# A change to a kernel

A Trainium2 kernel in raw Bass. Each change is traced through the code before it is run; then its result is given, and at the end why.

## The inputs

From the reference program:

~~~python
D_MODEL = 1024
BATCH = 1
SEQ = 256
DEPTH = 2
DN_ALPHA = (2.0 * DEPTH) ** 0.25
DN_BETA = (8.0 * DEPTH) ** -0.25
LN_EPS = 1e-5
RWKV_WIDTH = D_MODEL // 2
RWKV_HEAD = 64
RWKV_HEADS = RWKV_WIDTH // RWKV_HEAD
RWKV_W_RANK = 64
RWKV_A_RANK = 64
RWKV_G_RANK = 128
RWKV_GN_EPS = 1e-5 * RWKV_HEAD
RWKV_COLS = 3 * RWKV_WIDTH + RWKV_W_RANK + RWKV_A_RANK + RWKV_G_RANK
MLSTM_WIDTH = D_MODEL // 2
MLSTM_HEAD = 128
MLSTM_HEADS = MLSTM_WIDTH // MLSTM_HEAD
MLSTM_CONV = 4
MLSTM_CHUNK = 64
MLSTM_COLS = 4 * MLSTM_WIDTH + 2 * MLSTM_HEADS
FOX_HEAD = 64
FOX_HEADS = D_MODEL // FOX_HEAD
FOX_WIDTH = FOX_HEADS * FOX_HEAD
FOX_QBLOCK = 128
FOX_COLS = 4 * FOX_WIDTH + FOX_HEADS
PEER_HEADS = 8
PEER_NKEYS = 128
PEER_EXPERTS = PEER_NKEYS * PEER_NKEYS
PEER_TOPK = 16
PEER_DKEY = 256
PEER_DHALF = PEER_DKEY // 2
PEER_TOKBLOCK = 128
kernel_name = 'hybrid_rwkv7_mlstm_fox_peer'
~~~

The reference program's inputs, by name, type and shape:

~~~text
x: float32 [1, 256, 1024]
l0_w_in: float32 [1024, 3848]
l0_rwkv_mu: float32 [1792]
l0_rwkv_w0: float32 [512]
l0_rwkv_w_up: float32 [64, 512]
l0_rwkv_a0: float32 [512]
l0_rwkv_a_up: float32 [64, 512]
l0_rwkv_g_up: float32 [128, 512]
l0_rwkv_k_k: float32 [512]
l0_rwkv_k_a: float32 [512]
l0_rwkv_r_k: float32 [8, 64]
l0_rwkv_ln_g: float32 [8, 64]
l0_rwkv_ln_b: float32 [8, 64]
l0_mlstm_conv_w: float32 [4, 1024]
l0_mlstm_conv_b: float32 [1024]
l0_mlstm_ig_b: float32 [4]
l0_mlstm_fg_b: float32 [4]
l0_mlstm_hn_g: float32 [4, 128]
l0_mlstm_hn_b: float32 [4, 128]
l0_w_out: float32 [1024, 1024]
l0_ln1_g: float32 [1024]
l0_ln1_b: float32 [1024]
l0_peer_wq: float32 [1024, 2048]
l0_peer_k1: float32 [8, 128, 128]
l0_peer_k2: float32 [8, 128, 128]
l0_peer_u: float32 [16384, 1024]
l0_peer_v: float32 [16384, 1024]
l0_ln2_g: float32 [1024]
l0_ln2_b: float32 [1024]
l1_w_in: float32 [1024, 4112]
l1_fox_qn_g: float32 [16, 64]
l1_fox_kn_g: float32 [16, 64]
l1_fox_f_b: float32 [16]
l1_w_out: float32 [1024, 1024]
l1_ln1_g: float32 [1024]
l1_ln1_b: float32 [1024]
l1_peer_wq: float32 [1024, 2048]
l1_peer_k1: float32 [8, 128, 128]
l1_peer_k2: float32 [8, 128, 128]
l1_peer_u: float32 [16384, 1024]
l1_peer_v: float32 [16384, 1024]
l1_ln2_g: float32 [1024]
l1_ln2_b: float32 [1024]
~~~

## The kernel

This version passes the check below. Parts that the changes do not touch are left out, as marked.

~~~python
from contextlib import ExitStack
import concourse.bass as bass
from concourse import mybir
F32 = mybir.dt.float32
U32 = mybir.dt.uint32
ALU = mybir.AluOpType
ACT = mybir.ActivationFunctionType
AX_X = mybir.AxisListType.X
P = 128
D = 1024
SEQ = 256
NB = SEQ // P
# ... lines 13 to 18 left out
CH = 64
# ... lines 20 to 22 left out
MH, MN = 4, 128
LEVELS = [2, 4, 8, 16, 32]
GATE_COLS = 32 + MH
# ... lines 26 to 60 left out
def row_orders():
    pe, dve = {}, {}
    for n in range(2 * NB):
        for s in range(SLOTS):
            rows = dve if on_vector(n, s) else pe
            rows[(n, s)] = len(rows)
    return pe, dve
PE_ROW, DVE_ROW = row_orders()
def rows_before(rows, n):
    return sum(1 for m, _ in rows if m < n)
# ... lines 71 to 76 left out
BIG = 3.0e38
# ... lines 78 to 81 left out
def parameter_rows():
    rows, at = {}, 0
    for name, n in (("mu", RWKV_COLS // P), ("w0", RT), ("a0", RT), ("k_k", RT), ("k_a", RT), ("r_k", RT),
                    ("ln_g", RT), ("ln_b", RT), ("conv_w", 4 * 8), ("conv_b", 8), ("hn_g", MH), ("hn_b", MH),
                    ("qn_g", 8), ("kn_g", 8)):
        rows[name] = (at, n)
        at += n
    return rows, at
# ... lines 90 to 95 left out
            order.append(("att_turn", STEPS * b + s - 1))
        if s >= 2 and (s - 2) % 4 == 3:
            order.append(("att_out", 2 * b + (s - 2) // 4))
    return order
NORMS = [(0, 0), (0, 1), (1, 0), (2, 0), (1, 1), (2, 1), (3, 0), (3, 1)]
NORM_LOADS = [sum(NORMS[i][0] != NORMS[i - 1][0] for i in range(1, e + 1)) + 1 for e in range(len(NORMS))]
def bank_plan():
    plan = [("rwkv_in", 14), ("lora_w", 2), ("lora_a", 2), ("lora_g", 2), ("kk_norm", 2),
            ("conv_in", 8), ("bonus", 2), ("token_turn", 6), ("scores", 16), ("ab", 4), ("gates_in", 1), ("v_in", 2)]
# ... lines 105 to 111 stand in the diff
    plan += [("seq_x", 1), ("h_turn", 1), ("seq_u", 1), ("seq_y", 1), ("mix_out", 2)]
    plan += [("x_turn", 2), ("peer_q", 1), ("y_turn", 1), ("peer_s", 1), ("mix_out", 2)]
    plan += [("x_turn", 2), ("peer_q", 2), ("peer_s", 1), ("experts", 2)]
    for h in range(1, EH):
        plan += [("peer_q", 1)] * (h < EH - 1) + [("peer_s", 1)]
    for b in range(NB):
        plan += [("experts", 2), ("x_turn", 2), ("fox_f", 1), ("fox_qk", 4), ("fox_v", 2), ("fox_og", 2), ("fox_rms", 4)]
        plan += [(name, 1) for name, _ in attention_plan(b)]
        plan += [("o_turn", 2), ("mix_out", 2), ("x_turn", 2)] + [("peer_q", 1), ("peer_s", 1)] * GROUPS
    plan += [("experts", 2)]
    return plan
def build(nc, T, out):
    ROWS, NROWS = parameter_rows()
    ctx = ExitStack()
    with ctx:
# ... lines 127 to 129 left out
        def S(name):
            if name not in sems:
                sems[name] = ctx.enter_context(nc.semaphore(name))
            return sems[name]
# ... lines 134 to 160 left out
        def claim(pe, name, k):
            if former[(name, k)]:
                before, i = former[(name, k)]
                pe.wait_ge(S(before + "_taken"), i + 1)
            return bank(name, k)
# ... lines 166 to 199 left out
        def cut(at, n):
            assert at + n <= ARENA, (at, n)
            return A[:, at:at + n]
# ... lines 203 to 228 left out
        borrowed = {LAST_OUT: cut(28160, KT * STRIP), query_strip: cut(0, KT * STRIP)}
# ... lines 230 to 241 left out
        R = cut(0, 14 * SEQ)
        r_all, k_all, v_all = cut(0, 1024), cut(1024, 1024), cut(2048, 1024)
        xwa, xg = cut(3072, SEQ), cut(3328, SEQ)
        waup, gup = cut(3584, RW), cut(4096, RW)
        mq_all, mk_all, mo_all = (cut(at, 1024) for at in (4608, 5632, 7680))
        AR = cut(8704, 2048).rearrange("p (t b two n) -> p t b two n", t=RT, b=NB, two=2)
        beta_all, kappa_all, g_all, bonus_all = (cut(10752 + 1024 * i, 1024) for i in range(4))
        v_tok = cut(14848, 1024).rearrange("p (b c) -> p b c", b=NB)
        beta_tok = cut(0, 1024).rearrange("p (b c) -> p b c", b=NB)
        kappa_tok = cut(1024, 1024).rearrange("p (b c) -> p b c", b=NB)
        y_tok = cut(2048, 1024)
        SC = cut(15872, 8192).rearrange("p (u f n) -> p u f n", u=16, f=4)
# ... lines 254 to 260 stand in the diff
        conv_sig = lambda t: cut(33312 + 1024 * t, 1024)
        states = [cut(at, RT * RN).rearrange("p (t n) -> p t n", t=RT) for at in (35872, 30208)]
        h_tok = mq_all
        yT = cut(10752, 2048).rearrange("p (k n) -> p k n", k=KT)
        mr = sb("mrows", [P, 6, SEQ])
        pend = sb("pend", [P, RT, NCH])
        gcol = sb("gcol", [P, 4 * MH])
        stat = sb("stat", [P, 4, 16])
        ring = [cut(2 * D * place, 2 * D) for place in RING_PLACES]
        behind = lambda at, n: cut(RING * 2 * D + at, n)
# ... lines 271 to 302 left out
        fz, fl, fc = mr[:, 0, 0:P], mr[:, 0, P:SEQ], mr[:, 1, :]
        amin, asum, arec = mr[:, 3, 0:32], mr[:, 3, 32:64], mr[:, 3, 64:96]
        class Steps:
            def __init__(self, eng, name):
                self.eng, self.sem, self.n = eng, S(name), 0
            def then(self, ins):
                ins.then_inc(self.sem, 1)
                self.n += 1
            def settle(self):
                self.eng.wait_ge(self.sem, self.n)
# ... lines 313 to 366 left out
        def _(pool):
            st = Steps(pool, "pool_step")
            st.then(pool.memset(ident[:], 1.0))
            st.settle()
            pool.affine_select(out=ident[:], in_=ident[:], compare_op=ALU.is_equal, fill=0.0, base=0, pattern=[[1, P]],
                               channel_multiplier=-1).then_inc(S("ident_ready"), 1)
            for t, v in ((pair_ones, 1.0), (ones, 1.0), (masks, 1.0),
                         (early, 1.0), (causal_ts, 0.0), (cexp, 1.0)):
                st.then(pool.memset(t[:], v))
            st.then(pool.memset(vaug, 1.0))
            st.settle()
# ... lines 378 to 437 left out
        def _(pe):
            mm, tp = nc.tensor.matmul, nc.tensor.transpose
            filled, nth = [0], {}
            def done(ins, name):
                assert fills[(name, nth.get(name, 0))] == filled[0] + 1
                nth[name] = nth.get(name, 0) + 1
                filled[0] += 1
                ins.then_inc(S("banks_filled"), 1)
            def turn_x(first, b):
                for half in range(2):
                    ps = claim(pe, "x_turn", first + half).rearrange("p (k n) -> p k n", k=4)
# ... lines 449 to 452 left out
            def project(ps, w, c0, cols, tok=slice(0, SEQ)):
                for k in range(KT):
                    last = mm(ps, w[:, k, c0:c0 + cols], xT[:, k, tok], start=(k == 0), stop=(k == KT - 1))
                return last
            def mixer0():
                pe.wait_ge(S("xT_loaded"), 16)
                def value_strip(t):
                    w = next_strip(pe)
                    ps = claim(pe, "v_in", t)
                    for b in range(NB):
                        for k in range(KT):
                            last = mm(ps[:, b * STRIP:(b + 1) * STRIP], xT[:, k, b * P:(b + 1) * P], w[:, k, :],
                                      start=(k == 0), stop=(k == KT - 1))
                    done(last, "v_in")
                def two_tiles_a_strip(name, n):
                    for t in range(n):
                        if t % 2 == 0:
                            w = next_strip(pe)
                        done(project(claim(pe, name, t)[:, 0:SEQ], w, P * (t % 2), P), name)
# ... lines 472 to 476 left out
                for name, lo, hi, up, low in (("lora_w", 0, 64, waup, xwa), ("lora_a", 64, 128, waup, xwa),
                                              ("lora_g", 0, 128, gup, xg)):
                    for half in range(2):
                        ps = claim(pe, name, half)
                        for q in range(2):
                            t = 2 * half + q
                            last = mm(ps[:, q * SEQ:(q + 1) * SEQ], up[lo:hi, t * P:(t + 1) * P], low[lo:hi, :],
                                      start=True, stop=True)
                        done(last, name)
                def head_sums(name, ready):
                    pe.wait_ge(S("head_products"), ready)
                    for half in range(2):
                        done(mm(claim(pe, name, half), pair_ones[:], tmp[:, half * 512:(half + 1) * 512],
# ... lines 490 to 494 left out
                for i, src in enumerate((v_all, beta_all, kappa_all)):
                    for b in range(NB):
                        ps = claim(pe, "token_turn", NB * i + b).rearrange("p (t n) -> p t n", t=RT)
# ... lines 498 to 500 left out
                for u in range(16):
                    b, h = UNITS[u]
                    t, lo = h // 2, 64 * (h % 2)
                    ps = claim(pe, "scores", u)
                    ar = AR[lo:lo + 64, t, b, :, :].rearrange("p two n -> p (two n)")
                    c = t * SEQ + b * P
                    mm(ps[:, 0:256], beta_all[lo:lo + 64, c:c + P], ar, start=True, stop=True)
                    done(mm(ps[:, 256:512], kappa_all[lo:lo + 64, c:c + P], ar, start=True, stop=True), "scores")
                for g in range(4):
                    ps = claim(pe, "ab", g).rearrange("p (u n) -> p u n", u=4)
                    for q in range(4):
# ... lines 512 to 515 left out
                        last = mm(ps[:, q, :], AR[lo:lo + 64, t, b, 0, :], beta_all[lo:lo + 64, c:c + P],
# ... lines 517 to 519 left out
                ps = claim(pe, "gates_in", 0)
# ... lines 521 to 523 left out
                for i, m in enumerate(LEVELS):
                    last_level = m == LEVELS[-1]
                    for g in range(4):
                        pe.wait_ge(S("merge_ready"), 4 * i + g + 1)
                        ps = claim(pe, "inv_t", 4 * i + g)[:, 0:4 * CH].rearrange("p (u n) -> p u n", u=4)
                        for q in range(4):
                            last = mm(ps[:, q, :], LM[:, 4 * g + q, :], DC[:, 0, 4 * g + q, :], start=True, stop=True)
                        done(last, "inv_t")
                    for g in range(4):
                        pe.wait_ge(S("inv_t_taken"), 4 * i + g + 1)
                        pe.wait_ge(S("d_copied"), 4 * (i - 1) + g + 3 if i else 2)
                        ps = claim(pe, "inv_d", 4 * i + g).rearrange("p (two u n) -> p two u n", two=2, u=4)
                        for q in range(4):
                            u = 4 * g + q
                            if not last_level:
# ... lines 539 to 550 stand in the diff
                        c = (2 * i + b) * MH
                        last = tp(ps[:, c:c + MH], mr[0:MH, row, b * P:(b + 1) * P], ident[0:MH, 0:MH])
                done(last, "mrow_turn")
                for i in range(2):
                    ps = claim(pe, "mx_row", i)
                    for q in range(2):
                        h = 2 * i + q
# ... lines 558 to 563 stand in the diff
                        ps = claim(pe, "hnum", 2 * b + i).rearrange("p (q n) -> p q n", q=2)
                        for q in range(2):
                            h = 2 * i + q
                            for s in range(b + 1):
                                c = b * P if s == 0 else SEQ
                                last = mm(ps[:, q, 0:MN + 1], scT[:, h, c:c + P], vaug[:, s, h, 0:MN + 1],
                                          start=(s == 0), stop=(s == b))
                        done(last, "hnum")
                def turn_heads(name, src, b, sem):
                    pe.wait_ge(S(sem), b + 1)
                    ps = claim(pe, name, b).rearrange("p (t n) -> p t n", t=RT)
# ... lines 575 to 578 left out
                def gate_half(t, q):
                    if q == 0:
                        gate_strips[t] = next_strip(pe)
                    ps = claim(pe, "o_in", t)
# ... lines 583 to 585 left out
                def chunk_x(c):
                    if c:
                        pe.wait_ge(S("state_ready"), c)
                    chunk_rows(c, claim(pe, "seq_x", c), 0, [(2, v_tok[:, c // 2, :])], "seq_x")
                def chunk_u(c):
                    b, rows = c // 2, slice(CH * (c % 2), CH * (c % 2) + CH)
                    ps = claim(pe, "seq_u", c)
                    pe.wait_ge(S("seq_x_taken"), c + 1)
                    for h in range(RH):
                        last = mm(ps[rows, h * RN:(h + 1) * RN], DT[rows, UNIT[(b, h)], rows],
                                  seq_x[rows, h * RN:(h + 1) * RN], start=True, stop=True)
                    done(last, "seq_u")
                def chunk_state(c):
                    b, rows = c // 2, slice(CH * (c % 2), CH * (c % 2) + CH)
                    pe.wait_ge(S("seq_u_taken"), c + 1)
                    if c < NCH - 1:
                        ps = claim(pe, "seq_s", c).rearrange("p (t n) -> p t n", n=RN)
                        for h in range(RH):
                            t, hp = h // 2, 64 * (h % 2)
                            cols = slice(h * RN, (h + 1) * RN)
                            mm(ps[hp:hp + 64, t, :], kappa_tok[rows, b, cols], v_tok[rows, b, cols], start=True, stop=False)
                            last = mm(ps[hp:hp + 64, t, :], beta_tok[rows, b, cols], seq_u[rows, cols], start=False, stop=True)
                        done(last, "seq_s")
                def chunk_y(c):
                    chunk_rows(c, claim(pe, "seq_y", c), 1, [(3, v_tok[:, c // 2, :]), (1, seq_u)], "seq_y")
# ... lines 611 to 628 left out
                def project_out(b, tiles, ks, first, end):
                    for i in tiles:
                        ps = claim(pe, "mix_out", 2 * b + i)
                        for q in range(2):
                            for k in ks:
                                last = mm(ps[:, q * STRIP:(q + 1) * STRIP], yT[:, k, b * P:(b + 1) * P],
# ... lines 635 to 664 left out
            def chunk_rows(c, ps, which, products, name):
                b, lo = c // 2, CH * (c % 2)
                rows = slice(lo, lo + CH)
                def on_state(h, start, stop):
                    hp = 64 * (h % 2)
                    return mm(ps[rows, h * RN:(h + 1) * RN], AR[hp:hp + 64, h // 2, b, which, rows],
# ... lines 671 to 673 left out
                for h in range(RH):
# ... lines 675 to 678 left out
                    for i, (f, rhs) in enumerate(products):
                        last = mm(ps[rows, h * RN:(h + 1) * RN], SC[rows, UNIT[(b, h)], f, rows],
# ... lines 681 to 768 left out
            def mixer1(b, ex):
# ... lines 770 to 789 left out
                for s in range(STEPS + 2):
# ... lines 791 to 800 left out
                    if 1 <= s < STEPS + 1:
                        u = STEPS * b + s - 1
                        pe.wait_ge(S("exped"), 2 * u + 2)
                        ps = claim(pe, "att_turn", u)[:, 0:2 * w].rearrange("p (q s n) -> p q s n", q=2, n=P)
# ... lines 805 to 808 left out
                    if s >= 2:
                        u = STEPS * b + s - 2
                        pe.wait_ge(S("att_turn_taken"), u + 1)
                        if (s - 2) % 4 == 0:
                            out_ps = claim(pe, "att_out", u // 4)
                        for q in range(2):
                            h = 2 * (s - 2) + q
                            c = (h % EH) * FN
                            for k in range(b + 1):
                                last = mm(out_ps[:, c:c + FN], probT[:, u % 2, q, k, :], fv[:, k, h * FN:(h + 1) * FN],
# ... lines 819 to 821 left out
            def mixer1_tail(b, ex):
                for half in range(2):
                    pe.wait_ge(S("att_out_taken"), 2 * b + half + 1)
                    ps = claim(pe, "o_turn", 2 * b + half).rearrange("p (k n) -> p k n", k=4)
# ... lines 826 to 838 left out
                for g in range(GROUPS):
# ... lines 840 to 842 left out
                    ps = claim(pe, "peer_s", k).rearrange("p (q n) -> p q n", q=4)
# ... lines 844 to 859 left out
        def _(act):
            st = Steps(act, "scalar_step")
            af = nc.scalar.activation
# ... lines 863 to 866 left out
            ZERO, ONE, EPS_LN, EPS_RWKV, EPS_FOX = (cexp[:, i:i + 1] for i in range(5))
            def root(ready, n, ap, bias, scale, sem):
                act.wait_ge(S(ready), n)
                af(ap, ap, ACT.Sqrt, bias=bias, scale=scale).then_inc(S(sem), 1)
# ... lines 871 to 877 left out
            def mixer0():
# ... lines 879 to 881 left out
                for t in range(14):
                    ps = full(act, "rwkv_in", t)[:, 0:SEQ]
                    af(R[:, t * SEQ:(t + 1) * SEQ], ps, ACT.Identity, bias=ZERO, scale=one_mu[:, t:t + 1]
                       ).then_inc(S("rwkv_scaled"), 1)
                act.wait_ge(S("rwkv_in_taken"), 14)
                af(xg, xg, ACT.Sigmoid)
                af(xwa[0:64, :], xwa[0:64, :], ACT.Tanh).then_inc(S("lora_squashed"), 1)
                for name, dst, bias in (("lora_w", logw, "w0"), ("lora_a", a_all, "a0")):
                    for half in range(2):
                        ps = full(act, name, half)
                        for q in range(2):
                            t = 2 * half + q
                            last = af(dst[:, t * SEQ:(t + 1) * SEQ], ps[:, q * SEQ:(q + 1) * SEQ], ACT.Sigmoid,
                                      bias=par(bias, t), scale=1.0)
# ... lines 896 to 898 left out
                for half in range(2):
                    taken(af(tmp[:, half * 512:(half + 1) * 512], full(act, "kk_norm", half), ACT.Sqrt, bias=ZERO), "kk_norm")
                act.wait_ge(S("cum_ready"), 1)
                af(pfull, cumw, ACT.Exp)
                af(pinv, cumw, ACT.Exp, scale=-1.0)
                act.wait_ge(S("cum_ready"), 2)
                af(pprev, pprev, ACT.Exp).then_inc(S("decays"), 1)
                for t in range(8):
                    ps = full(act, "conv_in", t)[:, 0:SEQ]
                    dst = cut(4608 + t * SEQ, SEQ)
                    af(dst, ps, ACT.Identity, bias=par("conv_b", t), scale=par("conv_w", 24 + t)).then_inc(S("conv_scaled"), 1)
                for i, dst in enumerate((v_tok, beta_tok, kappa_tok)):
                    for b in range(NB):
                        taken(copy(dst[:, b, :], full(act, "token_turn", NB * i + b)), "token_turn")
                act.wait_ge(S("conv_in_taken"), 8)
                for t in range(2):
                    af(conv_sig(t), cut(4608 + t * 1024, 1024), ACT.Sigmoid).then_inc(S("conv_sigmoid"), 1)
# ... lines 916 to 930 stand in the diff
                    ps = full(act, "v_in", t)
                    for b in range(NB):
# ... lines 933 to 940 stand in the diff
                        ps = full(act, "inv_t", 4 * i + g)[:, 0:4 * CH].rearrange("p (u n) -> p u n", u=4)
                        for at in (0, CH):
                            copy(Tm[at:at + CH, us, at:at + CH], ps[at:at + CH])
                        taken(copy(Tc[:, us, :], ps), "inv_t")
                    if i + 1 < len(LEVELS):
                        for g in range(4):
# ... lines 947 to 952 stand in the diff
                def turned(name, b):
                    half, g, bias = {"y_turn": (0, "ln_g", "ln_b"), "h_turn": (1, "hn_g", "hn_b")}[name]
                    ps = full(act, name, b)
                    for t in range(RT):
                        last = af(yT[:, 4 * half + t, b * P:(b + 1) * P], ps[:, t * P:(t + 1) * P], ACT.Identity,
                                  bias=par(bias, t), scale=par(g, t))
                    taken(last, name)
                def take_gate(t):
                    taken(af(mo_all[:, t * 512:(t + 1) * 512], full(act, "o_in", t), ACT.Sigmoid), "o_in")
                def take_seq_x(c):
                    rows = slice(CH * (c % 2), CH * (c % 2) + CH)
                    taken(copy(seq_x[rows, :], full(act, "seq_x", c)[rows, :]), "seq_x")
                def take_seq_u(c):
                    rows = slice(CH * (c % 2), CH * (c % 2) + CH)
                    taken(af(seq_u[rows, :], full(act, "seq_u", c)[rows, :], ACT.Copy, scale=-1.0), "seq_u")
                def h_root(n, b):
                    root("head_var", n, stat[:, 1, b * MH:(b + 1) * MH], EPS_LN, 1.0 / MN, "head_std")
# ... lines 970 to 1030 left out
            class Weights:
                def __init__(self, n):
                    self.n, self.b, self.done = n, n % NB, 0
                def pair(self, p):
                    n, two = self.n, (2 * p, 2 * p + 1)
                    act.wait_ge(S("dots_done"), SLOTS * n + 2 * p + 2)
                    af(ga[:, self.b, 2 * p:2 * p + 2], hid[:, self.b, 2 * p:2 * p + 2], ACT.Gelu).then_inc(S("gelued"), 1)
                    act.wait_ge(S("gates_ready"), gates_before(n, 2 * p // TOPK))
                    act.wait_ge(S("gelued"), NPAIRS * n + p + 1)
                    for s in two:
                        w = ga[:, self.b, s:s + 1]
                        af(w, w, ACT.Copy, scale=gate[:, self.b, s:s + 1]).then_inc(S("weights"), 1)
                    for s in two:
# ... lines 1044 to 1049 left out
                        af(diag[k % DIAGS], ident[:], ACT.Copy, scale=ga[:, self.b, s:s + 1]
# ... lines 1051 to 1065 left out
            def gate_exp(n, h0, h1):
# ... lines 1067 to 1069 left out
                af(x, x, ACT.Exp).then_inc(S("gate_exp"), 1)
            def mixer1(b, ex):
# ... lines 1072 to 1082 left out
                for i in range(4):
                    strip_step(2 * i)
                    ps = wide(full(act, "fox_qk", 4 * b + i))
                    af(SQ[:, 4 * i:4 * i + 4, :], ps, ACT.Square).then_inc(S("squares"), 1)
# ... lines 1087 to 1106 left out
                af(fl, fl, ACT.Ln, bias=ONE).then_inc(S("f_log"), 1)
                for i in range(4):
                    taken(af(SQ[:, 4 * i:4 * i + 4, :], wide(full(act, "fox_rms", 4 * b + i)), ACT.Ln, bias=EPS_FOX), "fox_rms")
                for i in range(4):
                    act.wait_ge(S("fox_rms_taken"), 4 * b + i + 1)
                    af(SQ[:, 4 * i:4 * i + 4, :], SQ[:, 4 * i:4 * i + 4, :], ACT.Exp, scale=-0.5).then_inc(S("rms_ready"), 1)
                ex.pairs(RMS_PAIRS)
                w = P * (b + 1)
                for s in range(STEPS + 1):
                    if s < STEPS:
                        u = STEPS * b + s
                        for q in range(2):
                            k = 2 * u + q
                            act.wait_ge(S("att_taken"), k + 1)
                            af(lg[:, u % 2, q, 0:w], lg[:, u % 2, q, 0:w], ACT.Exp, bias=amin[:, k:k + 1], scale=-1.0,
# ... lines 1122 to 1171 left out
        def _(dve):
            v = nc.vector
            st = Steps(dve, "vector_step")
            tt, ts, stt = v.tensor_tensor, v.tensor_scalar, v.scalar_tensor_tensor
            def go(ins):
                st.then(ins)
                st.settle()
            def taken(ins, name):
                ins.then_inc(S(name + "_taken"), 1)
            def half_stats(b, c):
                st.then(v.bn_stats(lnst[:, b, 6 * c:6 * c + 6], halves(b)[c]))
            def layer_norm(e, known=0):
# ... lines 1184 to 1188 left out
                st.settle()
# ... lines 1190 to 1192 left out
                go(stt(x, x, mean, ln_par[:, 0, :], ALU.subtract, ALU.mult))
                dve.wait_ge(S("ln_std"), e + 1)
                go(v.reciprocal(rstd, lnmv[:, b, 1:2]))
                stt(x, x, rstd, ln_par[:, 1, :], ALU.mult, ALU.add).then_inc(S("x_normed"), 1)
                dve.wait_ge(S("x_normed"), e + 1)
            def head_norm(x, scratch, row, at, groups, n, norms, sem):
# ... lines 1199 to 1202 left out
                go(v.tensor_reduce(mean, g, AX_X, ALU.add))
                go(ts(mean, mean, 1.0 / n, None, ALU.mult))
                go(tt(g, g, wide(mean), ALU.subtract))
                go(tt(q, g, g, ALU.mult))
                v.tensor_reduce(ss, q, AX_X, ALU.add).then_inc(S("head_var"), 1)
                dve.wait_ge(S("head_std"), norms)
                go(v.reciprocal(ss, ss))
                tt(g, g, wide(ss), ALU.mult).then_inc(S(sem), 1)
            def log_sigmoid(z, t, o, ready, logged, n=1):
                stt(t, z, -1.0, z, ALU.mult, ALU.max).then_inc(S(ready), 1)
                dve.wait_ge(S(logged), n)
                go(stt(o, z, 0.0, t, ALU.min, ALU.subtract))
            def mlstm_values(b):
                for i in range(2):
                    n = 2 * b + i
                    ps = full(dve, "hnum", n).rearrange("p (q n) -> p q n", q=2)
                    d = dcol[:, 2 * n:2 * n + 2]
                    go(v.tensor_copy(d, ps[:, :, MN]))
                    go(stt(d, d, -1.0, d, ALU.mult, ALU.max))
                    go(tt(d, d, gcol[:, 2 * MH + MH * b + 2 * i:2 * MH + MH * b + 2 * i + 2], ALU.max))
                    go(v.reciprocal(d, d))
                    for q in range(2):
                        c = b * 512 + (2 * i + q) * MN
                        ins = ts(h_tok[:, c:c + MN], ps[:, q, 0:MN], d[:, q:q + 1], None, ALU.mult)
# ... lines 1227 to 1247 stand in the diff
                at_q, at_k = ROWS["qn_g"][0], ROWS["kn_g"][0]
                st.then(stt(kn8[:], pars[:, at_k:at_k + 8], -float(FN) ** 0.5, pars[:, at_q:at_q + 8], ALU.mult, ALU.mult))
                ts(one_mu[:], pars[:, 0:14], -1.0, 1.0, ALU.mult, ALU.add).then_inc(S("one_mu"), 1)
                for t in range(14):
                    dve.wait_ge(S("rwkv_scaled"), t + 1)
                    ps = full(dve, "rwkv_in", t)
                    dst = R[:, t * SEQ + 1:(t + 1) * SEQ]
                    taken(stt(dst, ps[:, 0:SEQ - 1], par("mu", t), dst, ALU.mult, ALU.add), "rwkv_in")
                dve.wait_ge(S("rwkv_in_taken"), 14)
                for t in range(RT):
                    st.then(ts(kk_all[:, t * SEQ:(t + 1) * SEQ], k_all[:, t * SEQ:(t + 1) * SEQ], par("k_k", t), None, ALU.mult))
                st.settle()
                tt(tmp, kk_all, kk_all, ALU.mult).then_inc(S("head_products"), 1)
                dve.wait_ge(S("lora_w_taken"), 2)
                go(ts(logw, logw, -float(2.718281828459045 ** -0.5), None, ALU.mult))
                for i in range(RT * NCH):
                    ins = v.tensor_tensor_scan(cumw[:, i * CH:(i + 1) * CH], ones[:, 0:CH], logw[:, i * CH:(i + 1) * CH], 0.0,
                                               ALU.mult, ALU.add)
                    if i < RT * NCH - 1:
                        st.then(ins)
                ins.then_inc(S("cum_ready"), 1)
                dve.wait_ge(S("cum_ready"), 1)
                tt(pprev, cumw, logw, ALU.subtract).then_inc(S("cum_ready"), 1)
                dve.wait_ge(S("kk_norm_taken"), 2)
                go(ts(tmp, tmp, 1e-12, None, ALU.max))
                go(v.reciprocal(tmp, tmp))
                go(tt(kk_all, kk_all, tmp, ALU.mult))
                dve.wait_ge(S("lora_a_taken"), 2)
                for t in range(RT):
                    c = slice(t * SEQ, (t + 1) * SEQ)
                    st.then(ts(tmp[:, c], a_all[:, c], 1.0, par("k_a", t), ALU.subtract, ALU.mult))
                st.settle()
                go(stt(k_all, tmp, 1.0, k_all, ALU.add, ALU.mult))
                for t in range(RT):
                    c = slice(t * SEQ, (t + 1) * SEQ)
                    ins = stt(tmp[:, c], r_all[:, c], par("r_k", t), k_all[:, c], ALU.mult, ALU.mult)
# ... lines 1284 to 1286 left out
                st.then(v.tensor_copy(pend[:], pfull.rearrange("p (t c n) -> p t c n", t=RT, c=NCH)[:, :, :, CH - 1]))
                st.then(tt(AR[:, :, :, 0, :], view(kk_all), view(pprev), ALU.mult))
                st.then(tt(AR[:, :, :, 1, :], view(r_all), view(pfull), ALU.mult))
                go(tt(beta_all, kk_all, a_all, ALU.mult))
                st.then(tt(beta_all, beta_all, pinv, ALU.mult))
                tt(kappa_all, k_all, pinv, ALU.mult).then_inc(S("scan_operands"), 1)
                for t in range(8):
                    dve.wait_ge(S("conv_scaled"), t + 1)
                    ps = full(dve, "conv_in", t)
                    for back in (1, 2, 3):
                        dst = cut(4608 + t * SEQ, SEQ)[:, back:SEQ]
                        ins = stt(dst, ps[:, 0:SEQ - back], par("conv_w", 8 * (3 - back) + t), dst, ALU.mult, ALU.add)
                        if back < 3:
                            go(ins)
# ... lines 1301 to 1312 left out
                for g in range(4):
                    us = slice(4 * g, 4 * g + 4)
                    ps = full(dve, "ab", g).rearrange("p (u n) -> p u n", u=4)
                    for at in (0, CH):
                        own = lambda x: x[at:at + CH, at:at + CH].unsqueeze(1).to_broadcast([CH, 4, CH])
                        ins = stt(DC[at:at + CH, 0, us, :], ps[at:at + CH, :, at:at + CH], -1.0, own(level_one), ALU.mult, ALU.mult)
                        if at == 0:
                            st.then(ins)
                    taken(ins, "ab")
                    st.then(stt(DT[:, us, :], SC[:, us, 0, :], -1.0, wide(level_mask[:, 0, :]), ALU.mult, ALU.mult))
                dve.wait_ge(S("ab_taken"), 4)
                st.settle()
                for g in range(4):
                    us = slice(4 * g, 4 * g + 4)
                    st.then(tt(DT[:, us, :], DT[:, us, :], wide(ident[:]), ALU.add))
                for at in (0, CH):
                    st.then(tt(DC[at:at + CH, 0, :, :], DC[at:at + CH, 0, :, :],
                               ident[at:at + CH, at:at + CH].unsqueeze(1).to_broadcast([CH, 16, CH]), ALU.add))
                st.settle()
                dve.sem_inc(S("d_begun"), 1)
                def merge_operand(i, g):
                    us = slice(4 * g, 4 * g + 4)
# ... lines 1335 to 1341 stand in the diff
                        us = slice(4 * g, 4 * g + 4)
                        ps = full(dve, "inv_d", 4 * i + g).rearrange("p (two u n) -> p two u n", two=2, u=4)
                        far = DT[0:CH, us, 0:CH]
                        if m == LEVELS[-1]:
                            tt(far, far, ps[0:CH, 1], ALU.subtract)
                            far = DT[CH:P, us, CH:P]
                            taken(tt(far, far, ps[CH:P, 1], ALU.subtract), "inv_d")
                        else:
# ... lines 1350 to 1356 stand in the diff
                    ps = full(dve, "mx_row", i)
                    for q in range(2):
                        h = 2 * i + q
                        st.then(ts(scT[:, h, 0:SEQ], ps[:, q * SEQ:(q + 1) * SEQ], gcol[:, h:h + 1], 0.0, ALU.add, ALU.min))
                        ins = ts(scT[:, h, SEQ:SEQ + P], ps[:, q * SEQ + P:(q + 1) * SEQ], gcol[:, MH + h:MH + h + 1], 0.0,
                                 ALU.add, ALU.min)
                        if q == 0:
                            st.then(ins)
                    taken(ins, "mx_row")
                    dve.wait_ge(S("mx_row_taken"), i + 1)
                    dve.sem_inc(S("mx_clamped"), 2)
                for h in range(MH):
                    dve.wait_ge(S("m_weights"), h + 1)
                    go(tt(scT[:, h, :], scT[:, h, :], causal_st, ALU.mult))
                    taken(tt(scT[:, h, :], full(dve, "qk", h)[:, 0:384], scT[:, h, :], ALU.mult), "qk")
# ... lines 1372 to 1381 left out
                def chunk_y(c):
                    b, rows = c // 2, slice(CH * (c % 2), CH * (c % 2) + CH)
                    taken(v.tensor_copy(y_tok[rows, b * 512:(b + 1) * 512], full(dve, "seq_y", c)[rows, :]), "seq_y")
                def h_norm(n, b):
                    cs = slice(b * 512, (b + 1) * 512)
                    dve.wait_ge(S("hnum_taken"), 2 * b + 2)
                    head_norm(h_tok[:, cs], mk_all[:, cs], 0, b * MH, MH, MN, n, "h_normed")
# ... lines 1389 to 1398 left out
                def mix_heads(b):
                    yr = yT[:, 0:RT, b * P:(b + 1) * P]
                    dve.wait_ge(S("y_turn_taken"), b + 1)
                    go(tt(yr, yr, block_of(bonus_all, b), ALU.add))
                    tt(yr, yr, block_of(g_all, b), ALU.mult).then_inc(S("mixed"), 1)
                def finish_block(b):
                    for i in range(2):
# ... lines 1406 to 1408 left out
                        taken(stt(x, x, ALPHA, full(dve, "mix_out", 2 * b + i), ALU.mult, ALU.add), "mix_out")
# ... lines 1410 to 1432 left out
            y_scratch = cut(3072, 1024)
            def halves(b):
                return [xres[:, b, c * 512:(c + 1) * 512] for c in range(2)]
            def top16(src, scratch, vals, idx, n, between):
                for i in range(n):
                    st.then(v.max(vals[:, i, 0:8], src[:, i, :]))
                between()
                st.settle()
                for i in range(n):
                    st.then(v.max_index(idx[:, i, 0:8], vals[:, i, 0:8], src[:, i, :]))
                    st.then(v.match_replace(scratch[:, i, :], vals[:, i, 0:8], src[:, i, :], -BIG))
                between()
                st.settle()
                for i in range(n):
                    st.then(v.max(vals[:, i, 8:16], scratch[:, i, :]))
                between()
                st.settle()
                for i in range(n):
                    st.then(v.max_index(idx[:, i, 8:16], vals[:, i, 8:16], scratch[:, i, :]))
                st.settle()
            gates_done = [0]
            def route(l, b, groups, between):
# ... lines 1455 to 1461 left out
                for g, (h0, h1) in enumerate(groups):
# ... lines 1463 to 1470 left out
                    st.then(v.tensor_copy(i16f[:, hs], iv[:, hs]))
                    go(tt(cv[:, hs], down(vv[:, hs, 0, :]), across(vv[:, hs, 1, :]), ALU.add))
                    top16(cand[:, hs, :], cscratch[:, hs, :], csc[:, hs, :], pos[:, hs, :], nh, meanwhile)
                    x = gate[:, b, slots].rearrange("p (h k) -> p h k", k=TOPK)
                    tt(x, csc[:, hs, :], csc[:, hs, 0:1].to_broadcast([P, nh, TOPK]), ALU.subtract).then_inc(S("gate_shifted"), 1)
# ... lines 1476 to 1494 left out
            class Stream:
# ... lines 1496 to 1509 left out
                def add(self, s):
                    k, g = DVE_ROW[(self.n, s)], SLOTS * self.n + s
                    w = ga[:, self.b, s:s + 1]
                    for c in range(2):
# ... lines 1514 to 1517 left out
                        else:
                            dve.wait_ge(S(f"half_sums{c}"), k)
                            stt(part, row, w, part, ALU.mult, ALU.add).then_inc(S(f"half_sums{c}"), 1)
# ... lines 1521 to 1542 left out
            def mixer1(b, ex):
                def decay_sizes():
                    dve.wait_ge(S("fox_f_taken"), b + 1)
                    stt(fl, fz, -1.0, fz, ALU.mult, ALU.max).then_inc(S("f_abs"), 1)
# ... lines 1547 to 1576 left out
                for s in range(STEPS):
# ... lines 1578 to 1580 left out
                    for q in range(2):
                        k = 2 * u + q
                        ps = full(dve, "att", k)[:, 0:w]
                        taken(v.tensor_tensor_reduce(out=lg[:, u % 2, q, 0:w], in0=ps, in1=causal_ts[:, SEQ + P - w:SEQ + P],
                                                     scale=1.0, scalar=BIG, op0=ALU.add, op1=ALU.min,
# ... lines 1586 to 1626 left out
def kernel(**inputs):
# ... lines 1628 to 1637 left out
    rows, n = parameter_rows()
# ... lines 1639 to 1674 left out
~~~

## The check

Each version is built for the chip and then run in the instruction-level simulator with its race detector on. The run must end, and the outputs must be finite and agree with the reference within bounds. A version can fail by a data race, a semaphore race, a deadlock, NaN or inf, wrong values, a read of memory that it has not written, or a refusal by the build. The simulator fills memory that was never written with NaN and refuses most reads of bytes that still belong to an earlier tile. The race detector takes semaphore waits and drains, with what follows from them, as order. Queue order serves between TensorE's matmuls and transposes, except in the row-tile case below; on another engine it does not order a compute instruction's write after an earlier compute instruction's read, whatever the distance. It also counts as data races, when nothing orders them, two engines on one PSUM bank and 32-partition quadrant, reads included; two matmuls from different row tiles of one tiling mode into one bank and quadrant; and two Pool instructions in which different Q7 cores both read or both write the same 16 partitions, the cores being counted from each operand's start partition. A wait on an engine's compute instruction covers its earlier compute instructions. Most reads of SBUF or PSUM bytes last written under another tensor's name are refused, padding included.

## Change 1, to the kernel above

~~~diff
--- before.py
+++ after.py
@@ -105,7 +105,7 @@
     for m in LEVELS:
         plan.append(("inv_t", 4))
         plan.append(("inv_d", 4))
-    plan += [("qk", 4), ("mrow_turn", 1), ("mx_row", 2)]
+    plan += [("mrow_turn", 1), ("mx_row", 2), ("qk", 4)]
     for c in range(NB):
         plan += [("seq_x", 1), ("seq_u", 1), ("o_in", 1), ("seq_s", 1), ("seq_y", 1), ("hnum", 2)]
     plan += [("seq_x", 1), ("h_turn", 1), ("seq_u", 1), ("seq_s", 1), ("seq_y", 1), ("y_turn", 1)]
@@ -254,7 +254,7 @@
         a_all, logw, cumw, pinv, pprev, pfull, kk_all, tmp = (cut(24064 + 1024 * i, 1024) for i in range(8))
         DT, Tm, LM = (cut(26112 + 2048 * i, 2048).rearrange("p (u n) -> p u n", u=16) for i in range(3))
         DC = cut(24064, 2048).rearrange("p (two u n) -> p two u n", two=2, u=16)
-        Tc = cut(34848, 1024).rearrange("p (u n) -> p u n", u=16)
+        Tc = cut(6656, 1024).rearrange("p (u n) -> p u n", u=16)
         vaug = cut(32256, NB * MH * 132).rearrange("p (b h n) -> p b h n", b=NB, h=MH)
         scT = cut(33312, MH * 384).rearrange("p (h n) -> p h n", h=MH)
         seq_x, seq_u = cut(34848, RW), cut(35360, RW)
@@ -539,12 +539,8 @@
                                 mm(ps[:, 0, q, :], DT[:, u, :], Tc[:, u, :], start=True, stop=True)
                             last = mm(ps[:, 1, q, :], Tm[:, u, :], DC[:, 1, u, :], start=True, stop=True)
                         done(last, "inv_d")
-                for h in range(MH):
-                    ps = claim(pe, "qk", h)
-                    q, k = mq_all[:, h * SEQ:(h + 1) * SEQ], mk_all[:, h * SEQ:(h + 1) * SEQ]
-                    mm(ps[:, 0:SEQ], k[:, 0:P], q, start=True, stop=True)
-                    done(mm(ps[:, SEQ:SEQ + P], k[:, P:SEQ], q[:, P:SEQ], start=True, stop=True), "qk")
                 pe.wait_ge(S("m_rows"), 1)
+                pe.wait_ge(S("silu"), 2)
                 ps = claim(pe, "mrow_turn", 0)
                 for i, row in enumerate((2, 5)):
                     for b in range(NB):
@@ -558,6 +554,11 @@
                         last = mm(ps[:, q * SEQ:(q + 1) * SEQ], ident[0:MH, h:h + 1].to_broadcast([MH, P]),
                                   mr[0:MH, 4, :], start=True, stop=True)
                     done(last, "mx_row")
+                for h in range(MH):
+                    ps = claim(pe, "qk", h)
+                    q, k = mq_all[:, h * SEQ:(h + 1) * SEQ], mk_all[:, h * SEQ:(h + 1) * SEQ]
+                    mm(ps[:, 0:SEQ], k[:, 0:P], q, start=True, stop=True)
+                    done(mm(ps[:, SEQ:SEQ + P], k[:, P:SEQ], q[:, P:SEQ], start=True, stop=True), "qk")
                 def values(b):
                     for i in range(2):
                         pe.wait_ge(S("qk_taken"), 2 * i + 2)
@@ -916,15 +917,16 @@
                 ps = full(act, "gates_in", 0)
                 af(mr[0:MH, 0, :], ps[0:MH, 0:SEQ], ACT.Identity, bias=small[0:MH, 0:1], scale=1.0)
                 taken(af(mr[0:MH, 1, :], ps[32:32 + MH, 0:SEQ], ACT.Identity, bias=small[0:MH, 1:2], scale=1.0), "gates_in")
-                act.wait_ge(S("m_abs"), 1)
-                st.then(af(mr[0:MH, 3, :], mr[0:MH, 3, :], ACT.Exp, scale=-1.0))
-                st.settle()
-                af(mr[0:MH, 3, :], mr[0:MH, 3, :], ACT.Ln, bias=ONE[0:MH]).then_inc(S("m_log"), 1)
-                act.wait_ge(S("m_neg"), 1)
-                af(mr[0:MH, 5, :], mr[0:MH, 5, :], ACT.Exp).then_inc(S("m_rows"), 1)
+                def decay_logs():
+                    act.wait_ge(S("m_abs"), 1)
+                    st.then(af(mr[0:MH, 3, :], mr[0:MH, 3, :], ACT.Exp, scale=-1.0))
+                    st.settle()
+                    af(mr[0:MH, 3, :], mr[0:MH, 3, :], ACT.Ln, bias=ONE[0:MH]).then_inc(S("m_log"), 1)
+                def row_exp():
+                    act.wait_ge(S("m_neg"), 1)
+                    af(mr[0:MH, 5, :], mr[0:MH, 5, :], ACT.Exp).then_inc(S("m_rows"), 1)
                 act.wait_ge(S("t_zeroed"), 1)
                 act.wait_ge(S("d_begun"), 1)
-                act.wait_ge(S("silu"), 2)
                 for at in (0, CH):
                     copy(DC[at:at + CH, 1, :, :], DT[at:at + CH, :, at:at + CH]).then_inc(S("d_copied"), 1)
                 def take_values(t):
@@ -933,8 +935,6 @@
                         last = copy(vaug[:, b, 2 * t:2 * t + 2, 0:MN],
                                     ps[:, b * STRIP:(b + 1) * STRIP].rearrange("p (h n) -> p h n", n=MN))
                     taken(last, "v_in")
-                for t in range(2):
-                    take_values(t)
                 for i in range(len(LEVELS)):
                     for g in range(4):
                         us = slice(4 * g, 4 * g + 4)
@@ -947,6 +947,13 @@
                             us = slice(4 * g, 4 * g + 4)
                             act.wait_ge(S("inv_d_taken"), 4 * i + g + 1)
                             copy(DT[CH:P, us, CH:P], DC[CH:P, 1, us, :]).then_inc(S("d_copied"), 1)
+                    if i == 0:
+                        for t in range(2):
+                            take_values(t)
+                    if i == 1:
+                        decay_logs()
+                    if i == 2:
+                        row_exp()
                 for h in range(MH):
                     act.wait_ge(S("mx_clamped"), h + 1)
                     af(scT[:, h, :], scT[:, h, :], ACT.Exp).then_inc(S("m_weights"), 1)
@@ -1227,21 +1234,24 @@
                         if q == 0:
                             st.then(ins)
                     taken(ins, "hnum")
+            rows = [mr[0:MH, i, :] for i in range(6)]
+            def mlstm_sizes():
+                dve.wait_ge(S("gates_in_taken"), 1)
+                stt(rows[3], rows[1], -1.0, rows[1], ALU.mult, ALU.max).then_inc(S("m_abs"), 1)
             def mlstm_rows():
-                dve.wait_ge(S("gates_in_taken"), 1)
-                rows = [mr[0:MH, i, :] for i in range(6)]
-                log_sigmoid(rows[1], rows[3], rows[1], "m_abs", "m_log")
+                dve.wait_ge(S("m_log"), 1)
+                go(stt(rows[1], rows[1], 0.0, rows[3], ALU.min, ALU.subtract))
                 go(v.tensor_tensor_scan(rows[3], ones[0:MH, :], rows[1], 0.0, ALU.mult, ALU.add))
                 go(tt(rows[2], rows[0], rows[3], ALU.subtract))
                 go(v.tensor_tensor_scan(rows[4], rows[2], rows[2], 0.0, ALU.max, ALU.max))
                 go(tt(rows[5], rows[3], rows[4], ALU.add))
                 go(ts(rows[5], rows[5], -1.0, None, ALU.mult))
                 ts(rows[4], rows[4], -1.0, None, ALU.mult).then_inc(S("m_neg"), 1)
+            def mlstm_silu():
                 dve.wait_ge(S("conv_sigmoid"), 1)
                 stt(mq_all, mq_all, float(MN) ** -0.5, conv_sig(0), ALU.mult, ALU.mult).then_inc(S("silu"), 1)
                 dve.wait_ge(S("conv_sigmoid"), 2)
                 tt(mk_all, mk_all, conv_sig(1), ALU.mult).then_inc(S("silu"), 1)
-                dve.wait_ge(S("silu"), 2)
             def mixer0():
                 dve.wait_ge(S("constants"), 1)
                 dve.wait_ge(S("params_loaded"), 16)
@@ -1335,7 +1345,7 @@
                     tt(LM[:, us, :], SC[:, us, 0, :], wide(level_mask[:, i + 1, :]), ALU.mult).then_inc(S("merge_ready"), 1)
                 for g in range(4):
                     merge_operand(0, g)
-                mlstm_rows()
+                mlstm_sizes()
                 dve.wait_ge(S("d_copied"), 2)
                 for i, m in enumerate(LEVELS):
                     for g in range(4):
@@ -1350,7 +1360,12 @@
                             tt(far, far, ps[0:CH, 1], ALU.subtract)
                             taken(tt(DC[:, :, us, :], DC[:, :, us, :], ps, ALU.subtract), "inv_d")
                             merge_operand(i + 1, g)
+                    if i == 1:
+                        mlstm_silu()
+                    if i == 2:
+                        mlstm_rows()
                 dve.wait_ge(S("inv_d_taken"), 4 * len(LEVELS))
+                dve.wait_ge(S("silu"), 2)
                 taken(v.tensor_copy(gcol[:], full(dve, "mrow_turn", 0)[:, 0:16]), "mrow_turn")
                 dve.wait_ge(S("mrow_turn_taken"), 1)
                 for i in range(2):
~~~

### Trace

1. The hunks, in order.
 - `bank_plan`: `qk` (4) moves behind `mrow_turn` (1) and `mx_row` (2). `v_in` (2) stays in front of the levels.
 - `Tc` moves from columns 34848..35872 of the arena to 6656..7680.
 - PE: the `qk` loop moves behind `mx_row`, and `pe.wait_ge(S("silu"), 2)` is added before `mrow_turn`.
 - ACT: the gate-row work becomes `decay_logs` (m_abs, m_log) and `row_exp` (m_neg, m_rows). The wait on `silu` goes.
 - ACT: `take_values(0)` and `take_values(1)` move from before the level loop to the end of trip i == 0. `decay_logs` runs after i == 1 and `row_exp` after i == 2.
 - DVE: `mlstm_rows` splits into `mlstm_sizes`, `mlstm_rows` and `mlstm_silu`. They run before the loop, after i == 2 and after i == 1. A wait on `silu` is added before `mrow_turn` is read.

2. Plan order against issue order. `done` asserts `fills[(name, nth)] == filled + 1`. After level 32 the PE finishes `mrow_turn`, `mx_row` 0 and 1, then `qk` 0 to 3. The new plan line reads 1, 2, 4 in that order. The counts match, so the assert holds.

3. Does the new `Tc` overlap anything live? `conv_in` uses 4608 + 256·t for t to 7, ending at 6656. `mk_all` is 5632..6656 and `mo_all` begins at 7680. So 6656..7680 lies exactly between them. `R` ends at 3584, `waup` at 4096, `gup` at 4608. `Tc` is written by `taken(copy(Tc[:, us, :], ps), "inv_t")`, and PE reads it in `inv_d` after `pe.wait_ge(S("inv_t_taken"), 4 * i + g + 1)`, so each read follows its write. `RING_PLACES` is in a left-out line; nothing printed in this mixer touches the gap.

4. Was the old `silu` wait on ACT needed for anything else? `conv_sig(1)` is 34336..35360, which overlapped the old `Tc` at 34848. With `Tc` gone, the remaining overlaps among the printed cuts are `scT` (33312..34848) and `seq_x` (34848..35360). DVE writes `scT` after `dve.wait_ge(S("silu"), 2)`. ACT writes `seq_x` only after the bank `seq_x` fills, and PE issues that fill after its own wait on `silu` 2. Both are ordered. `qk` reads `mq_all` and `mk_all` behind the same PE wait.

5. Gate rows. `mlstm_sizes` waits for `gates_in_taken` 1; that wait covers the earlier ACT write of row 0 too. It writes row 3 and posts `m_abs`. ACT reads row 3 after `m_abs`, settles, and posts `m_log` after the Ln. DVE waits for `m_log` before it reads row 3 and rewrites row 1. `m_neg` then covers row 5 and row 4, ACT's Exp posts `m_rows`, and PE waits for that. Each semaphore gets one increment and one value. No race here.

6. Do the interleaved row jobs block each other? ACT after i == 1 needs `m_abs`, which DVE posted before the loop. DVE after i == 1 needs `conv_sigmoid` 1 and 2, posted by ACT much earlier. DVE after i == 2 needs `m_log`, posted by ACT after i == 1. ACT after i == 2 needs `m_neg` from DVE, which by then depends on nothing later from ACT. These four close without a cycle.

7. `take_values` is the remaining move, and it decides when two PSUM banks come free. `claim` does
 `before, i = former[(name, k)]` and `pe.wait_ge(S(before + "_taken"), i + 1)`.
 So a bank's next user blocks PE until the former user is taken. The question: does anything in level 0 wait for the `v_in` banks?

8. Count fills from `v_in` on, by the plan: `v_in` 0 and 1 are places p and p+1. `inv_t` 0..3 are p+2..p+5. `inv_d` 0..3 are p+6..p+9. That is ten banks' worth, and the Trainium skill gives PSUM eight banks per partition. Each `claim` gives one bank: `inv_d` takes the whole 512 columns (`two=2, u=4`, 64 wide). Under a rotation over eight banks, p+8 and p+9, `inv_d` 2 and 3, get the banks of `v_in` 0 and 1. A rotation over fewer banks meets them earlier: with six, `inv_d` 0 and 1.

9. Run ACT's first trip under that rotation. It takes `inv_t` 0..3. Then, since i + 1 < 5, it runs
 `act.wait_ge(S("inv_d_taken"), 4 * i + g + 1)` for g = 0..3, values 1, 2, 3, 4. Only after g = 3 does `if i == 0:` reach `take_values`.
 - At g = 2 ACT waits for `inv_d_taken` 3.
 - DVE posts the third count after `full(dve, "inv_d", 2)`, so after PE fills `inv_d` 2.
 - PE first runs `claim(pe, "inv_d", 2)`, which waits for `v_in_taken` 1.
 - `v_in_taken` 1 comes from ACT's `take_values(0)`, behind the ACT wait.
 The ring is PE → ACT → DVE → PE. No other engine posts `v_in_taken`. In the old code `take_values` stood before the loop, so `v_in_taken` 2 came without any `inv_d`.

10. Could the bank assignment avoid this? `former` and `bank` are in left-out lines 134 to 160. With eight banks and ten fills, at least two of the ten must reuse a bank inside the window. They could harmlessly reuse `inv_t` banks, which ACT frees before the `inv_d` waits. That requires an assignment that passes over the two oldest banks in favour of younger ones. The attention part shows that the assignment is not one plain rotation everywhere: `att_out` is claimed at `(s - 2) % 4 == 0` and done three steps later, with about nine fills between, so such a long holder must sit outside an eight-deep rotation. Setting long holders aside leaves fewer banks for the rest, which brings the reuse of `v_in` sooner. `v_in` and `inv_d` are both short-lived in the passing code, so nothing there would set `v_in` apart. The ring is therefore likely, though not proven by a printed line.

11. The remaining data paths. `vaug` is read by `hnum` after `qk_taken`; DVE takes `qk` after `m_weights`, which ACT posts after `take_values`. That order holds. `mx_row` banks are taken before DVE waits for `m_weights`, and ACT reaches `m_weights` after `mx_clamped`. `mrow_turn`, `mx_row` and `qk` are seven banks, and PE running ahead into `qk` needs only older banks freed. No further cycle appears.

12. Weighing. Moving `Tc`, splitting the rows and reordering `qk` all close on printed waits. The delayed `take_values` keeps two banks held through a level that needs eight more, and ACT waits in that level for `inv_d` 2 and 3 before freeing them. With banks handed out in turn, this stops on every schedule at level 0, before any output. The forecast is a deadlock among PE, ACT and DVE; the doubt is only the unprinted bank assignment.

Verdict before the run: it deadlocks (chance of passing: 13 in 100).

### Result

The version deadlocked.

~~~text
DeadlockException: Deadlock detected!
simulate(): machine quiescent with 61 timeline(s) still parked — deadlock:
  core 0 I-10960: parked on SemWait { wait: SyncWait { sync_type: semaphore, id: 108, ant_name: Some("banks_filled"), wait_mode: sem_ge_imm, wait_value: Some(68), wait_reg: None }, receive_overhead_ns: 7 }
  core 0 I-2813: parked on SemWait { wait: SyncWait { sync_type: semaphore, id: 147, ant_name: Some("v_in_taken"), wait_mode: sem_ge_imm, wait_value: Some(1), wait_reg: None }, receive_overhead_ns: 29 }
[cut]
~~~

## Trying a fix

Step 9 found this ring. By the plan, `banks_filled` 68 is `inv_d` 2, which DVE's `full` awaits, while PE's `v_in_taken` 1 is its claim. ACT's own line is cut. `take_values` must precede ACT's `inv_d_taken` waits; after the first `inv_t` copies keeps the delay.

~~~diff
--- before.py
+++ after.py
@@ -943,4 +943,7 @@
                             copy(Tm[at:at + CH, us, at:at + CH], ps[at:at + CH])
                         taken(copy(Tc[:, us, :], ps), "inv_t")
+                    if i == 0:
+                        for t in range(2):
+                            take_values(t)
                     if i + 1 < len(LEVELS):
                         for g in range(4):
@@ -948,7 +951,4 @@
                             act.wait_ge(S("inv_d_taken"), 4 * i + g + 1)
                             copy(DT[CH:P, us, CH:P], DC[CH:P, 1, us, :]).then_inc(S("d_copied"), 1)
-                    if i == 0:
-                        for t in range(2):
-                            take_values(t)
                     if i == 1:
                         decay_logs()
~~~

ACT now frees both `v_in` banks after four `inv_t` fills and before any `inv_d` wait, so PE can claim `inv_d` 2 and 3. The plan and every count stay as they are. `decay_logs` and `row_exp` hold no bank. What remains is a fault that the early stop hid: the new `Tc` columns against left-out uses of the arena, or an order that the removed `silu` wait gave. The printed lines show neither. Chance of passing: 82 in 100.

The patched version passed the check.

The run confirms that releasing both banks before the waits ends the ring and that no second fault was hidden; the patched version was not run on a chip. It cures the fault, adds no wait, and gives up the part of the delay that ran past the `inv_d` waits. "must precede ACT's `inv_d_taken` waits" asks too much: by these fills, only the wait for 3 has to follow `take_values(0)`, and the wait for 4 `take_values(1)`. The message shows the first of these two; the second rests on step 8's count, since the bank assignment is not printed.

## Why change 1 failed

The rule comes from the code: `claim` makes a bank's next user wait at `pe.wait_ge(S(before + "_taken"), i + 1)`, so an engine may not wait for that user's result before it posts the former user's release. Before the change, `take_values` stood in front of the level loop, where both releases came without any `inv_d`. The Trainium skill's page on hangs lists unsatisfiable semaphore waits as a cause, so a chip would hang too; not run there.

The trace in hindsight. Steps 8 and 9 decided it, and both hold. Step 10 rested in part on left-out lines (`former`, `bank`, part of the attention plan). Its "about nine fills between" agrees, for the first `att_out` of a block, with the printed two `att` and one `att_turn` a step. Its inference that long holders leave fewer banks and so bring the reuse of `v_in` sooner was wrong for this place. The result bears out a distance of eight for this place, neither six nor a skip past `v_in`. The other moves, closed in steps 2 to 6 and 11, stand in the patched version, which passed, though no run tested any of them alone.

To carry over. When the release of a PSUM bank is moved later on an engine, number the fills and find the next claim of that bank; then check that no wait the engine now meets before the release depends on that claim's fill or on anything that PE issues after the claim.
